# Two-stream hybrid network of conv, state-space, RWKV, attention and gated mixers

A Trainium2 kernel in Tile, and a series of changes to it. Each change is traced through the code, then its result is given.

The kernel runs a token stream and a context stream as Python generators that `weave` interleaves by an estimated clock, `self.now()`. Each weight block that a stream requests passes through `get`: a DMA into `w`, then a split on ScalarE and VectorE into F32R halves `whi` and `wlo`, which TensorE multiplies in three passes, as in `mm3`. In the second phase the context stream leads, and the token stream takes shared blocks from `cache`; `par` interleaves short chains inside a stream, and `ada` runs as side work paced by `self.credit`. Temporaries come from tagged pools (`ta`, `tb` and `tc` with 3 buffers, `td` and `te` with 2, the `st` bank with 1), larger tiles from numbered slots. Tile orders conflicting accesses and hands a slot on once its earlier tile has had its last access.

## The inputs

The reference program's inputs, by name, type and shape:

~~~text
x: float32 [1, 256, 1024]
p: float32 [4, 1, 256, 256]
conv_w_in: float32 [2, 1024, 4096]
conv_k: float32 [2, 3, 1024]
conv_w_out: float32 [2, 1024, 1024]
ssm_w_in: float32 [1, 1024, 2048]
ssm_lam_re: float32 [1, 64, 64]
ssm_lam_im: float32 [1, 64, 64]
ssm_log_dt: float32 [1, 64]
ssm_b_re: float32 [1, 64, 64, 16]
ssm_b_im: float32 [1, 64, 64, 16]
ssm_c_re: float32 [1, 64, 16, 64]
ssm_c_im: float32 [1, 64, 16, 64]
ssm_d: float32 [1, 1024]
ssm_w_glu: float32 [1, 1024, 1024]
ssm_b_glu: float32 [1, 1024]
ssm_w_out: float32 [1, 1024, 1024]
rwkv_mu: float32 [1, 6, 1024]
rwkv_w_rkvz: float32 [1, 4, 1024, 1024]
rwkv_w0: float32 [1, 1024]
rwkv_w1: float32 [1, 1024, 64]
rwkv_w2: float32 [1, 64, 1024]
rwkv_a0: float32 [1, 1024]
rwkv_a1: float32 [1, 1024, 64]
rwkv_a2: float32 [1, 64, 1024]
rwkv_k_k: float32 [1, 1024]
rwkv_k_a: float32 [1, 1024]
rwkv_r_k: float32 [1, 16, 64]
rwkv_lnx_g: float32 [1, 1024]
rwkv_lnx_b: float32 [1, 1024]
rwkv_w_out: float32 [1, 1024, 1024]
ple_proj: float32 [4, 256, 1024]
ple_gate: float32 [4, 1024, 1024]
ln_g: float32 [4, 1024]
ln_b: float32 [4, 1024]
c_2: float32 [1, 1024]
ctx_2: float32 [1, 256, 1024]
c_ctx_2: float32 [1024]
norm_g_2: float32 [2, 3, 1024]
ada_w_2: float32 [2, 1024, 9216]
ada_b_2: float32 [2, 9216]
ffn_w1_2: float32 [2, 2, 1024, 2816]
ffn_w3_2: float32 [2, 2, 1024, 2816]
ffn_w2_2: float32 [2, 2, 2816, 1024]
ab_w_in_2: float32 [1, 1024, 1824]
ab_a_qn_2: float32 [1, 64]
ab_a_kn_2: float32 [1, 64]
ab_b_qn_2: float32 [1, 96]
ab_b_kn_2: float32 [1, 96]
ab_b_kvn_2: float32 [1, 256]
ab_b_wukv_2: float32 [1, 256, 1024]
ab_w_out_2: float32 [1, 1024, 1024]
cd_w_in_2: float32 [1, 1024, 4096]
hgrn_lb_2: float32 [2, 2, 512]
cd_c_gn_2: float32 [1, 64]
cd_d_qn_2: float32 [1, 64]
cd_d_kn_2: float32 [1, 64]
cd_d_rpb_2: float32 [1, 8, 15, 31]
cd_w_out_2: float32 [1, 1024, 1024]
~~~

## The kernel

This version passes the check below. Parts that the changes do not touch are left out, as marked.

~~~python
import itertools
from contextlib import ExitStack
import numpy as np
import concourse.bass as bass
import concourse.tile as tile
from concourse import mybir
F32 = mybir.dt.float32
F32R = mybir.dt.float32r
U8 = mybir.dt.uint8
AF = mybir.ActivationFunctionType
ALU = mybir.AluOpType
AX = mybir.AxisListType
PSUM = bass.MemoryType.PSUM
D = 1024
S = 256
NCH = D // 128
ALPHA = 8 ** 0.25
MAGIC = 12582912.0
TWO_PI = 6.2831853
FFN_PARTS = ((0, 8), (8, 16), (16, 22))
def tiles_of(w, cols):
    return np.stack([w[:, c:c + 128] for c in cols])
# ... lines 23 to 26 left out
def wblocks(w, cols=None, mt=1):
    cols = range(0, w.shape[1], 128) if cols is None else cols
    return blocks(tiles_of(w, cols), mt)
# ... lines 30 to 33 left out
def fcols(v):
    v = np.asarray(v)
    return v.reshape(-1, v.shape[-1] // 128, 128).transpose(2, 0, 1).reshape(128, -1)
def tok(x):
    return np.ascontiguousarray(x.T.reshape(-1, 128, x.shape[0]).transpose(1, 0, 2))
class Cols:
    def __init__(self):
        self.at, self.parts, self.n = {}, [], 0
# ... lines 42 to 46 left out
    def array(self):
        return np.ascontiguousarray(np.concatenate(self.parts, axis=1))
def constants():
# ... lines 50 to 77 left out
    c.add("cos_a", np.tile(ca.T, (2, 1)))
    c.add("sin_a", np.tile(sa.T, (2, 1)))
# ... lines 80 to 108 left out
def pack(inp):
# ... lines 110 to 153 left out
    F = 2816
# ... lines 155 to 175 left out
    two = lambda v: np.tile(np.asarray(v).reshape(-1, 1), (2, 1))
# ... lines 177 to 203 left out
class Stream:
    def __init__(self, net, gen, cache=None, lead=False, shared=()):
        self.net, self.gen, self.cache, self.lead, self.shared = net, gen, cache, lead, shared
        self.ready, self.done, self.req = 0.0, False, None
# ... lines 208 to 216 left out
    def wants_shared(self):
        return isinstance(self.req, tuple) and self.req[0] in self.shared
    def blocked(self):
# ... lines 220 to 223 left out
        return self.req[:2] not in self.cache and not self.other.done
    def step(self):
        if not isinstance(self.req, tuple):
            self.advance(None)
            return
        shared, key = self.wants_shared(), self.req[:2]
        if shared and not self.lead and key in self.cache:
            w = self.cache.pop(key)
        else:
            w = self.net.get(self.req)
            if shared and self.lead:
                self.cache[key] = w
        self.advance(w)
class TensorE:
    def __init__(self, net):
        self.net, self.t = net, net.nc.tensor
    def matmul(self, out, lhsT, rhs, start, stop):
        n = 1
        for d in rhs.shape[1:]:
            n *= d
        self.net.cost += max(n * (1 if rhs.dtype == F32R else 4), 128) / 2400.0
        self.t.matmul(out, lhsT=lhsT, rhs=rhs, start=start, stop=stop)
# ... lines 246 to 248 left out
class Net:
    def __init__(self, tc, ap, pat, cat, es):
# ... lines 251 to 256 left out
        self.pr = self.const.tile([128, ap["params"].shape[1]], F32, name="pr")
        self.xp = self.pool(es, "x", 1)
        self.ctx = self.xp.tile([128, NCH, S], F32, name="ctx")
        self.mod = self.const.tile([128, 2, 72, 2], F32, name="mod")
        self.fixed = {}
        for i, e in enumerate((1e-5, 1e-6, 64e-5, MAGIC, 1.5707963)):
            t = self.const.tile([128, 1], F32, name=f"fixed{i}")
            nc.gpsimd.memset(t, e)
            self.fixed[e] = t
        self.psum = {n: self.pool(es, "p_" + n, b, PSUM) for n, b in (("mm", 3), ("st", 1), ("ca", 2), ("cb", 2))}
        self.ws = self.pool(es, "w_s", 4)
        self.wp = self.pool(es, "w_p", 4)
        self.t1 = self.pool(es, "t1", 3)
        self.slots = self.pool(es, "slots", 1)
        self.few = self.pool(es, "few", 1)
        self.side, self.pace, self.credit = None, 0.0, 0.0
        self.acts = None
        self.chains = 0
    def pool(self, es, name, bufs, space=None):
        kw = dict(name=name, bufs=bufs, reuse_waits="tile")
        if space is not None:
            kw["space"] = space
        return es.enter_context(self.tc.tile_pool(**kw))
    def ps(self, pool="mm"):
        return self.psum[pool].tile([128, 512], F32, name="ps_" + pool)
    def slot(self, i, shape, name, dt=F32):
        return self.slots.tile([128, *shape], dt, name=name, tag=f"s{i}")
    def pair(self, i, j, name):
        return tuple(self.slot(k, [NCH, S], f"{name}_{q}", F32R) for k, q in ((i, "hi"), (j, "lo")))
    def tmp(self, tag, n=S):
        return self.t1.tile([128, n], F32, name=tag, bufs=2 if tag in ("td", "te") else 3)
    def consts(self, group, tile_=None):
        src = self.ap["const_" + group]
        self.cs[group] = self.const.tile([128, src.shape[1]], F32, name="cs_" + group) if tile_ is None else tile_
        self.nc.sync.dma_start(out=self.cs[group], in_=src)
    def c(self, name, n=128, off=0):
        g, k = self.cat[name]
        return self.cs[g][:, k + off:k + off + n]
    def p(self, name, off=0, n=1):
        k = self.pat[name] + off
        return self.pr[:, k:k + n]
    def act(self, out, in_, func, **kw):
        if func == AF.Ln:
            if self.acts != "ln":
                p = self.nc.scalar.preload_act_table_set("natural_log_exp_and_others")
                self.tc.keep_in_program_order(p)
                self.acts = "ln"
                i = self.nc.scalar.activation(out=out, in_=in_, func=func, **kw)
                self.tc.keep_in_program_order(i)
                return
        elif func == AF.Exp:
            self.acts = self.acts or "exp"
        elif func in (AF.Tanh, AF.Silu, AF.Sigmoid, AF.Sin, AF.Gelu_apprx_tanh):
            self.acts = None
        self.nc.scalar.activation(out=out, in_=in_, func=func, **kw)
    def now(self):
        return self.cost + self.idle
    def weave(self, streams, main=None):
        while not (main.done if main else all(s.done for s in streams)):
            live = [s for s in streams if not s.done and not s.blocked()]
            s = next((s for s in live if s.ready <= self.now()), None)
            if s is None:
                self.idle += min(s.ready for s in live) - self.now() + 1e-6
            else:
                s.step()
    def par(self, gens, width):
        todo, live = iter(gens), []
        while True:
            while len(live) < width and (not live or self.chains < 3):
                g = next(todo, None)
                if g is None:
                    break
                live.append([g, 0.0, None])
                self.chains += 1
            if not live:
                return
            c = next((c for c in live if c[1] <= self.now()), None)
            if c is None:
                yield max(min(c[1] for c in live) - self.now(), 0.01)
                continue
            try:
                y = c[0].send(c[2])
            except StopIteration:
                live.remove(c)
                self.chains -= 1
                continue
            c[2] = None
            if isinstance(y, tuple):
                c[2] = yield y
            else:
                c[1] = self.now() + y
    def get(self, req):
        nc = self.nc
        name, i, kc, cols = req
        n = kc * cols
        w = self.ws.tile([128, 1024], F32, name="w")
        hi = self.wp.tile([128, 1024], F32R, name="whi")
        lo = self.wp.tile([128, 1024], F32R, name="wlo")
        nc.sync.dma_start(out=w[:, :n], in_=self.ap[name][i])
        nc.scalar.activation(out=hi[:, :n], in_=w[:, :n], func=AF.Copy)
        nc.vector.tensor_tensor(out=lo[:, :n], in0=w[:, :n], in1=hi[:, :n].bitcast(F32), op=ALU.subtract)
        self.credit = self.credit + self.pace if self.side is not None else 0.0
        while self.side is not None and self.credit >= 1:
            self.credit -= 1
            if next(self.side, 1):
                self.side = None
        r = lambda t: t[:, :n].rearrange("p (k m) -> p k m", k=kc)
        return r(hi), r(lo)
    def split(self, x, hi, lo):
        self.nc.scalar.activation(out=hi, in_=x, func=AF.Copy)
        self.nc.vector.tensor_tensor(out=lo, in0=x, in1=hi.bitcast(F32), op=ALU.subtract)
    def mm3(self, out, w, x, m=0, k0=0, start=True, stop=True):
        T = self.T
        (wh, wl), (xh, xl) = w, x
        kc = wh.shape[1]
        for k in range(kc):
            f = lambda t: t[:, k, m * 128:(m + 1) * 128]
            g = lambda t: t[:, k0 + k, :]
            T.matmul(out, lhsT=f(wh), rhs=g(xh), start=start and k == 0, stop=False)
            T.matmul(out, lhsT=f(wh), rhs=g(xl), start=False, stop=False)
            T.matmul(out, lhsT=f(wl), rhs=g(xh), start=False, stop=stop and k == kc - 1)
    def mm3t(self, out, x, w, t0, k0=0, start=True, stop=True):
        T = self.T
# ... lines 380 to 386 left out
    def linear(self, name, x, take, kc=8, mt=1, tiles=None):
        n = self.ap[name].shape[0]
        for b in range(n):
            if tiles is not None and b not in tiles:
                continue
            w = yield (name, b, kc, mt * 128)
            for m in range(mt):
                ps = self.ps()
                self.mm3(ps[:, :S], w, x, m)
                take(b * mt + m, ps[:, :S])
    def bsum(self, lhsT, src, nch, n=S):
        ps = self.ps("st")
        for k in range(nch):
            self.T.matmul(ps[:, :n], lhsT=lhsT, rhs=src(k), start=k == 0, stop=k == nch - 1)
        return ps[:, :n]
    def rsqrt(self, ms, eps, scale=1.0):
        V = self.nc.vector
        y, t = self.tmp("tc"), self.tmp("tc")
        self.act(y, ms, AF.Ln, bias=self.fixed[eps] if eps else 0.0, scale=scale)
        self.act(y, y, AF.Exp, scale=-0.5)
        self.nc.scalar.activation(out=t, in_=y, func=AF.Square)
        V.scalar_tensor_tensor(out=t, in0=ms, scalar=eps / scale, in1=t, op0=ALU.add, op1=ALU.mult)
        V.scalar_tensor_tensor(out=y, in0=t, scalar=3.0 / scale, in1=y, op0=ALU.subtract, op1=ALU.mult)
        return y
    def load_x(self):
        x = self.xp.tile([128, NCH, S], F32, name="x")
# ... lines 413 to 418 left out
    def first(self):
        X = self.load_x()
        X = yield from self.ple_norm((yield from self.conv(X, 0)), 0)
        X = yield from self.ple_norm((yield from self.ssm(X)), 1, False)
        X = yield from self.ple_norm((yield from self.rwkv(X)), 2)
        self.side, self.pace = self.ada(0, range(3, 9), 12), 0.4
        X = yield from self.ple_norm((yield from self.conv(X, 1)), 3, False)
        self.out_x = X[0]
    def conv(self, X, j):
        nc = self.nc
        x, xs = X
        g = self.pair(2, 3, "g")
        st = {}
        def take(t, ps):
            m, q = divmod(t, 4)
            if q == 0:
                st["cg"] = self.tmp("ta")
                nc.scalar.activation(out=st["cg"], in_=ps, func=AF.Copy)
            elif q == 1:
                u = self.tmp("tb", S + 2)
                nc.gpsimd.memset(u[:, 0:2], 0.0)
                nc.vector.tensor_tensor(out=u[:, 2:], in0=st["cg"], in1=ps, op=ALU.mult)
                c = st["c"] = self.tmp("ta")
                k = lambda i: self.p("conv_k", (j * 3 + i) * NCH + m)
                nc.vector.tensor_scalar(out=c, in0=u[:, 0:S], scalar1=k(0), scalar2=None, op0=ALU.mult)
                nc.vector.scalar_tensor_tensor(out=c, in0=u[:, 1:S + 1], scalar=k(1), in1=c, op0=ALU.mult, op1=ALU.add)
                nc.vector.scalar_tensor_tensor(out=c, in0=u[:, 2:S + 2], scalar=k(2), in1=c, op0=ALU.mult, op1=ALU.add)
            elif q == 2:
                st["z"] = self.tmp("te")
                self.act(st["z"], ps, AF.Silu)
                nc.vector.tensor_tensor(out=st["c"], in0=st["c"], in1=st["z"], op=ALU.mult)
            else:
                c = st["c"]
                nc.vector.tensor_tensor(out=c, in0=c, in1=ps, op=ALU.mult)
                self.split(c, g[0][:, m], g[1][:, m])
# ... lines 454 to 465 left out
    def ple_proj(self, i):
        nc = self.nc
        t = self.slot(9, [2, 2, S], "p_split", F32R)
        ph, pl = t[:, 0], t[:, 1]
        pp = self.slot(10, [NCH, S], "pp")
        for k in range(2):
            pf = self.tmp("te")
            nc.sync.dma_start(out=pf, in_=self.ap["pT"][i][:, k])
            self.split(pf, ph[:, k], pl[:, k])
        yield from self.linear(f"ple_proj{i}", (ph, pl), lambda m, ps: nc.scalar.activation(out=pp[:, m], in_=ps, func=AF.Copy), 2, 4)
        return pp
    def ple_norm(self, R, i, split=True):
        nc = self.nc
        r, rs = R
        pp = yield from self.ple_proj(i)
        def take(m, ps):
            t = self.tmp("ta")
            self.act(t, ps, AF.Tanh, scale=0.5)
            nc.vector.scalar_tensor_tensor(out=t, in0=t, scalar=1.0, in1=pp[:, m], op0=ALU.add, op1=ALU.mult)
# ... lines 485 to 495 left out
        x = self.xp.tile([128, NCH, S], F32, name="x")
# ... lines 497 to 504 left out
    def ssm(self, X):
        nc = self.nc
        x, xs = X
        V, A, T = nc.vector, nc.scalar, self.T
        N = S // 2
        tsh = self.few.tile([128, N], F32, name="tsh", tag="few0")
        self.consts("ssm", tsh)
        t11 = self.slot(11, [2048], "ssm_s11")
        cnt = itertools.count()
        small = lambda: (lambda k: t11[:, k:k + 32])(1024 + 32 * next(cnt))
        tt = lambda o, a, b, op: V.tensor_tensor(out=o, in0=a, in1=b, op=op)
        MUL, ADD, SUB = ALU.mult, ALU.add, ALU.subtract
        half_pi = self.fixed[1.5707963]
        lr, li = self.p("lam_re", n=32), self.p("lam_im", n=32)
        rho, f2 = (self.few.tile([128, 32], F32, name=n) for n in ("rho", "f2"))
        dt, er, f, k = (small() for _ in range(4))
        self.act(dt, self.p("log_dt", n=32), AF.Exp)
        tt(er, lr, dt, MUL)
        self.act(rho, er, AF.Exp)
        tt(f, li, dt, MUL)
        V.tensor_scalar(out=f, in0=f, scalar1=0.15915494309189535, scalar2=None, op0=MUL)
        V.tensor_scalar(out=k, in0=f, scalar1=MAGIC, scalar2=MAGIC, op0=ADD, op1=SUB)
        tt(f, f, k, SUB)
        s1, c1, xr, xi, den, cr, ci, t = (small() for _ in range(8))
        self.act(s1, f, AF.Sin, scale=TWO_PI / 2)
        A.activation(out=c1, in_=f, func=AF.Abs)
        self.act(c1, c1, AF.Sin, scale=-TWO_PI / 2, bias=half_pi)
        tt(xr, s1, s1, MUL)
        tt(xr, xr, rho, MUL)
        V.tensor_scalar(out=t, in0=rho, scalar1=-1.0, scalar2=None, op0=ADD)
        V.scalar_tensor_tensor(out=xr, in0=xr, scalar=-2.0, in1=t, op0=MUL, op1=ADD)
        tt(xi, s1, c1, MUL)
        V.scalar_tensor_tensor(out=xi, in0=xi, scalar=2.0, in1=rho, op0=MUL, op1=MUL)
        tt(den, lr, lr, MUL)
        tt(t, li, li, MUL)
# ... lines 540 to 543 left out
        tt(cr, cr, t, ADD)
        tt(cr, cr, den, MUL)
        tt(ci, xi, lr, MUL)
        tt(t, xr, li, MUL)
        tt(ci, ci, t, SUB)
        tt(ci, ci, den, MUL)
        ar, c2r, c2i = (small() for _ in range(3))
        V.tensor_scalar(out=ar, in0=xr, scalar1=1.0, scalar2=None, op0=ADD)
        tt(c2r, ar, cr, MUL)
        tt(t, xi, ci, MUL)
        tt(c2r, c2r, t, SUB)
        tt(c2i, ar, ci, MUL)
        tt(t, xi, cr, MUL)
        tt(c2i, c2i, t, ADD)
        tt(rho, rho, rho, MUL)
        tt(f2, f, f, ADD)
        V.tensor_scalar(out=k, in0=f2, scalar1=MAGIC, scalar2=MAGIC, op0=ADD, op1=SUB)
        tt(f2, f2, k, SUB)
        sq = lambda i: self.slot(i, [2, 32, 32], f"ssm_s{i}")
        bm, bbar, cm, ca = sq(10), sq(9), sq(13), sq(12)
        btmp = self.slot(8, [1, 32, 32], "ssm_s8")[:, 0]
        bT = [self.slot(2 + i, [2, NCH, 128], f"bT{i}") for i in range(2)]
        gm = t11[:, :1024].rearrange("p (c n) -> p c n", c=NCH)
        for q in range(4):
            nc.sync.dma_start(out=(bm, cm)[q // 2][:, q % 2], in_=self.ap["ssm_bc"][q].rearrange("p (j h) -> p j h", j=32))
        bro = lambda v: v.unsqueeze(2).to_broadcast([128, 32, 32])
        merge = lambda t: t.rearrange("p j h -> p (j h)")
        def complex_mul(out, m, vr, vi):
            tt(out[:, 0], m[:, 0], bro(vr), MUL)
# ... lines 573 to 576 left out
            tt(out[:, 1], out[:, 1], btmp, ADD)
        complex_mul(ca, cm, ar, xi)
        for m_ in (cm, ca):
            A.activation(out=m_[:, 1], in_=m_[:, 1], func=AF.Copy, scale=-1.0)
        for s_, (vr, vi) in enumerate(((cr, ci), (c2r, c2i))):
            complex_mul(bbar, bm, vr, vi)
            for q in range(2):
# ... lines 584 to 614 left out
        def pairs(j):
# ... lines 616 to 639 left out
            for q in range(2):
                V.tensor_tensor_scan(out=w[:, q], data0=rho[:, j:j + 1].to_broadcast([128, N]), data1=w[:, q], initial=0.0, op0=MUL, op1=ADD)
            tt(m1, w, co, MUL)
            tt(m2, w, si, MUL)
# ... lines 644 to 646 left out
            yield 4.0
            if c not in yps:
                yps[c] = self.ps("cb")
            yp = two(yps[c][:, :S])
            for r, cc in ((0, ca), (1, cm)):
                for q in range(2):
                    T.matmul(yp[rows, r], lhsT=cc[:, q, j], rhs=sg[:, q, r:r + N], start=q == 0, stop=r == 1 and q == 1)
                if r == 0:
                    T.matmul(yp[rows, 0], lhsT=gm[:, c, rows], rhs=uc[:, 0, i], start=False, stop=True)
            free.append(q_)
            left[c] -= 1
            if left[c] == 0:
                V.scalar_tensor_tensor(out=halves(y[:, c]), in0=halves(u[:, c]), scalar=self.p("ssm_d", c), in1=two(yps.pop(c)[:, :S]), op0=MUL, op1=ADD)
        yield from self.par((pairs(j) for j in range(32)), 3)
        yield 1.0
# ... lines 662 to 667 left out
        hb = self.few.tile([128, NCH], F32, name="hb")
# ... lines 669 to 678 left out
    HALVES = (slice(0, 64), slice(64, 128))
    def rwkv(self, X):
        nc = self.nc
        x, _ = X
        V, A, T, G = nc.vector, nc.scalar, self.T, nc.gpsimd
        MUL, ADD, SUB = ALU.mult, ALU.add, ALU.subtract
# ... lines 685 to 698 left out
        ka, ka1, hw0, ha0 = (self.few.tile([128, NCH], F32, name=n) for n in ("ka", "ka1", "hw0", "ha0"))
# ... lines 700 to 742 left out
        for q in range(2):
            a, b = (self.slot(2 * q + i, [2048], f"rw_t{2 * q + i}") for i in range(2))
            h = half[:, 1024 * q:1024 * q + 1024]
            s_ = dict(arz=a[:, :1024], p1=[a[:, 1024:1536], a[:, 1536:]], bk=h, bv=self.few.tile([128, S], F32, name=f"bv{q}", tag=f"few{q}"), tag=("ca", "cb")[q])
# ... lines 747 to 752 left out
        def heads(f):
# ... lines 754 to 761 left out
            w2 = self.few.tile([128, 128], F32, name="w2", bufs=2)
# ... lines 763 to 791 left out
            wl = self.few.tile([128, 4], F32, name="wl", bufs=2)
# ... lines 793 to 912 left out
    def ada(self, l, parts, slot):
        nc = self.nc
        cb = self.slot(slot, [2, D], "cond")
        nc.sync.dma_start(out=cb, in_=self.ap["cond"].unsqueeze(0).to_broadcast([128, 2, D]))
        self.act(cb, cb, AF.Silu)
        for i in parts:
            m = self.mod[:, l, i * NCH:(i + 1) * NCH]
            for t in range(NCH):
                w, junk = self.ws.tile([128, D], F32, name="w"), self.ws.tile([128, D], F32, name="w")
                nc.sync.dma_start(out=w, in_=self.ap[f"ada{l}"][i * NCH + t])
                for s, o in ((0, junk), (1, w)):
                    nc.vector.scalar_tensor_tensor(out=o, in0=w, scalar=1.0, in1=cb[:, s], op0=ALU.mult, op1=ALU.mult, accum_out=m[:, t, s:s + 1])
                if t == NCH - 1:
                    nc.vector.tensor_tensor(out=m, in0=m, in1=self.p("ada_b", l * 72 + i * NCH, NCH).unsqueeze(2).to_broadcast([128, NCH, 2]), op=ALU.add)
                yield 0
    def m(self, l, i, k, s):
        return self.mod[:, l, i * NCH + k, s:s + 1]
    def norm_mod(self, l, g, i, x, s):
        nc = self.nc
        sq = self.slot(4 * s + 2, [NCH, S], "sq")
        ga = self.few.tile([128, NCH], F32, name="ga", bufs=2)
        nc.vector.scalar_tensor_tensor(out=ga, in0=self.mod[:, l, (i + 1) * NCH:(i + 2) * NCH, s], scalar=1.0, in1=self.p("norm_g", (l * 3 + g) * NCH, NCH), op0=ALU.add, op1=ALU.mult)
        for k in range(NCH):
            nc.scalar.activation(out=sq[:, k], in_=x[:, k], func=AF.Square)
        yield 2.5
        ms = self.bsum(self.c("mean"), lambda k: sq[:, k], NCH)
        rs = self.rsqrt(ms, 1e-6)
        hi, lo = self.pair(4 * s, 4 * s + 1, f"h{s}")
        for k in range(NCH):
            t = self.tmp("tc")
            sh = self.m(l, i, k, s)
            nc.vector.scalar_tensor_tensor(out=t, in0=x[:, k], scalar=ga[:, k:k + 1], in1=rs, op0=ALU.mult, op1=ALU.mult)
            nc.scalar.activation(out=hi[:, k], in_=t, func=AF.Identity, bias=sh)
            nc.vector.scalar_tensor_tensor(out=lo[:, k], in0=t, scalar=sh, in1=hi[:, k].bitcast(F32), op0=ALU.add, op1=ALU.subtract)
        yield 5.0
        return hi, lo
    def ffn(self, l, h, x, s):
        nc = self.nc
        T = self.T
        g, i = (0, 0) if h == 0 else (2, 6)
        xs = yield from self.norm_mod(l, g, i, x, s)
        gt = self.few.tile([128, NCH], F32, name="gt", bufs=2)
        nc.vector.tensor_scalar(out=gt, in0=self.mod[:, l, (i + 2) * NCH:(i + 3) * NCH, s], scalar1=0.5, scalar2=None, op0=ALU.mult)
        dh, dl = self.pair(4 * s + 2, 4 * s + 3, f"d{s}")
        for j, (m0, m1) in enumerate(FFN_PARTS):
            for m in range(m0, m1):
                w = yield (f"ffn_in{l}{h}", 2 * m, 8, 128)
                ps = self.ps()
                self.mm3(ps[:, :S], w, xs)
                t = self.tmp("td")
                self.act(t, ps[:, :S], AF.Silu)
                w = yield (f"ffn_in{l}{h}", 2 * m + 1, 8, 128)
                ps = self.ps()
                self.mm3(ps[:, :S], w, xs)
                nc.vector.tensor_tensor(out=t, in0=t, in1=ps[:, :S], op=ALU.mult)
                self.split(t, dh[:, m % 8], dl[:, m % 8])
            n = m1 - m0
            yield 0.8
            for mt in range(NCH):
                wh, wl = yield (f"ffn_out{j}{l}{h}", mt, n, 128)
                ps = self.ps()
                for k in range(n):
                    q = (m0 + k) % 8
                    T.matmul(ps[:, :S], lhsT=wh[:, k], rhs=dh[:, q], start=k == 0, stop=False)
                    T.matmul(ps[:, :S], lhsT=wh[:, k], rhs=dl[:, q], start=False, stop=False)
                    T.matmul(ps[:, :S], lhsT=wl[:, k], rhs=dh[:, q], start=False, stop=k == n - 1)
                nc.vector.scalar_tensor_tensor(out=x[:, mt], in0=ps[:, :S], scalar=gt[:, mt:mt + 1], in1=x[:, mt], op0=ALU.mult, op1=ALU.add)
        yield 0.8
    def add_gated(self, l, i, x, s):
        def take(k, ps):
            self.nc.vector.scalar_tensor_tensor(out=x[:, k], in0=ps, scalar=self.m(l, i, k, s), in1=x[:, k], op0=ALU.mult, op1=ALU.add)
        return take
    def head_norm(self, outs, src, mean, gain, kind=None, tag="ca"):
        nc = self.nc
        V = nc.vector
        sq = self.tmp("ta")
        nc.scalar.activation(out=sq, in_=src, func=AF.Square)
        yield 0.5
        ms = self.bsum(mean, lambda _: sq, 1)
        rs = self.rsqrt(ms, 1e-6)
        if kind is None:
            for h, o in outs:
                V.scalar_tensor_tensor(out=o, in0=src[h], scalar=gain[h], in1=rs[h], op0=ALU.mult, op1=ALU.mult)
            return
        t = self.tmp("tb")
        V.scalar_tensor_tensor(out=t, in0=src, scalar=gain, in1=rs, op0=ALU.mult, op1=ALU.mult)
        yield 1.6
        ps = self.ps(tag)
        self.T.matmul(ps[:, :S], lhsT=self.c("rot_" + kind), rhs=t, start=True, stop=True)
        v = self.tmp("tc")
        V.tensor_tensor(out=v, in0=ps[:, :S], in1=self.c("sin_" + kind, S), op=ALU.mult)
        V.tensor_tensor(out=t, in0=t, in1=self.c("cos_" + kind, S), op=ALU.mult)
        for h, o in outs:
            V.tensor_tensor(out=o, in0=t[h], in1=v[h], op=ALU.add)
    def head_tile(self, name, b, xs, outs, mean, gain, kind, tag):
        w = yield (name, b, 8, 128)
        ps = self.ps(tag)
        self.mm3(ps[:, :S], w, xs)
        yield from self.head_norm(outs, ps[:, :S], mean, gain, kind, tag)
    def soft(self, q, k, nk, scale, pf, pt, qt, bias=None):
        nc = self.nc
        V, A, T = nc.vector, nc.scalar, self.T
        kc = nk // 128
        qs = slice(qt * 128, qt * 128 + 128)
        p = pf.pop(0)
        if bias is not None:
            nc.sync.dma_start(out=p[:, :S], in_=bias)
# ... lines 1020 to 1022 left out
        mx, nb, sm = (self.few.tile([128, 1], F32, name=n, bufs=6) for n in ("mx", "nb", "sm"))
# ... lines 1024 to 1038 left out
        pf.append(p)
    def attend(self, tiles, nk, pf, slots, done):
        left, pts = {}, {}
        def chain(t, qt, e):
# ... lines 1043 to 1057 left out
    def ab_shared(self):
        kava = self.slot(9, [1536], "kava")
        ka = kava[:, :1024].rearrange("p (e t) -> p e t", e=2)
        self.nc.gpsimd.memset(ka, 0.0)
        kb = [self.slot(10 + i, [4, 2 * S], f"kb{i}") for i in range(2)]
        p = self.slot(13, [4, 2 * S], "p")
        return dict(ka=ka, va=kava[:, 1024:].rearrange("p (c n) -> p c n", c=4), kb=lambda h: kb[h // 4][:, h % 4], vb=self.slot(12, [4, 512], "vb"),
                    kvs=self.slot(8, [2, 2, 2, S], "kvs", F32R), p=[p[:, i] for i in range(4)])
    def mixer_ab(self, sh, l, x, s):
        nc = self.nc
        V, A, T = nc.vector, nc.scalar, self.T
        xs = yield from self.norm_mod(l, 1, 3, x, s)
        at = slice(s * S, s * S + S)
        kind = (lambda k: k) if s == 0 else (lambda k: None)
        tag = ("ca", "cb")[s]
        every = slice(0, 128)
        t_ = self.slot(4 * s + 2, [7, S], "qa")
        qa, kv, kr = t_[:, 0:4], t_[:, 4:6], t_[:, 6]
        qb = self.slot(4 * s + 3, [8, S], "qb")
        kvs = sh["kvs"][:, s, 0], sh["kvs"][:, s, 1]
        yield from self.linear("ab_in", xs, lambda t, ps: A.activation(out=kv[:, t] if t < 2 else kr, in_=ps, func=AF.Copy), tiles=range(0, 3))
        def latent():
            sq = [qb[:, j] for j in range(2)]
            for j in range(2):
                A.activation(out=sq[j], in_=kv[:, j], func=AF.Square)
            yield 0.8
            ms = self.bsum(self.c("mean"), lambda j: sq[j], 2)
            rs = self.rsqrt(ms, 1e-6, 4.0)
            for j in range(2):
                V.scalar_tensor_tensor(out=kv[:, j], in0=kv[:, j], scalar=self.p("b_kvn", j), in1=rs, op0=ALU.mult, op1=ALU.mult)
                self.split(kv[:, j], kvs[0][:, j], kvs[1][:, j])
            yield 2.5
        def values():
            w = yield ("ab_in", 4, 8, 128)
            ps = self.ps()
            self.mm3(ps[:, :S], w, xs)
            w = self.tmp("te")
            A.activation(out=w, in_=ps[:, :S], func=AF.Copy)
            yield 0.6
# ... lines 1097 to 1100 left out
        tile_a = lambda b, outs, gain: self.head_tile("ab_in", b, xs, outs, self.c("bdmean"), self.p(gain), kind("a"), tag)
        first = [latent(), tile_a(3, [(h, sh["ka"][h, e, at]) for e, h in enumerate(self.HALVES)], "a_kn"), values()]
        first += [tile_a(5 + t, [(every, qa[:, t])], "a_qn") for t in range(4)]
        yield from self.par(first, 2)
        w = yield ("ab_uv", 0, 2, 512)
        for tk in range(2):
            ps = self.ps()
            self.mm3t(ps, kvs, w, tk * 128)
            A.activation(out=sh["vb"][:, 2 * s + tk], in_=ps, func=AF.Copy)
        uk = {}
        def key(h):
            if h % 4 == 0:
                uk[0] = yield ("ab_uk", h // 4, 2, 512)
            ps = self.ps(tag)
            self.mm3(ps[:, :S], uk[0], kvs, h % 4)
            t = sh["kb"](h)[:, at]
            V.tensor_tensor(out=t, in0=kr, in1=ps[:, :S], op=ALU.add)
            yield from self.head_norm([(every, t)], t, self.c("b96"), self.p("b_kn"), kind("b"), tag)
        yield from self.par((key(h) for h in range(8)), 2)
        yield from self.par((self.head_tile("ab_in", 9 + h, xs, [(every, qb[:, h])], self.c("b96"), self.p("b_qn"), kind("b"), tag) for h in range(8)), 2)
        yield 1.5
        ks, c0, nk = slice(s * S, 2 * S), 2 * s, (2 - s) * S
        tiles = []
        for t in range(4):
            tiles.append((lambda e, t=t: qa[:, t], lambda e: sh["ka"][:, e, ks], lambda e, c: sh["va"][:, c0 + c, self.HALVES[e]], 64 ** -0.5, None))
        for t in range(4):
            tiles.append((lambda e, t=t: qb[:, 2 * t + e], lambda e, t=t: sh["kb"](2 * t + e)[:, ks], lambda e, c, t=t: sh["vb"][:, c0 + c, 64 * (2 * t + e):64 * (2 * t + e) + 64], 96 ** -0.5, None))
        o = [qa[:, t] for t in range(4)] + [qb[:, 2 * t] for t in range(4)]
        yield from self.par(self.attend(tiles, nk, sh["p"], (4 * s, 4 * s + 1), lambda t, ps: A.activation(out=o[t], in_=ps, func=AF.Copy)), 2)
        os_ = self.pair(4 * s, 4 * s + 1, f"o{s}")
        for t in range(NCH):
# ... lines 1132 to 1135 left out
    def cd_shared(self):
        V, A = self.nc.vector, self.nc.scalar
        f = [self.slot(8 + i, [4, 2 * S], f"f{i}") for i in range(2)]
        vv = [self.slot(10 + i, [2, 1024], f"vv{i}") for i in range(2)]
        misc = self.slot(13, [2048], "misc")
        sc = misc[:, :1024].rearrange("p (d c e n) -> p d c e n", d=2, c=4, e=2)
        self.nc.gpsimd.memset(sc, 0.0)
        sm = self.few.tile([128, 5, 8], F32, name="lower")
        mx, l0, l1, fa, fb = (sm[:, i] for i in range(5))
        tt = lambda o, a, b, op: V.tensor_tensor(out=o, in0=a, in1=b, op=op)
        p0, p1 = self.p("lb", 0, 8), self.p("lb", 8, 8)
        tt(mx, p0, p1, ALU.max)
        tt(l0, p0, mx, ALU.subtract)
        tt(l1, p1, mx, ALU.subtract)
        self.act(l0, l0, AF.Exp)
        self.act(l1, l1, AF.Exp)
        tt(mx, l0, l1, ALU.add)
        V.reciprocal(out=mx, in_=mx)
        tt(l0, l0, mx, ALU.mult)
        tt(l1, l1, mx, ALU.mult)
        V.tensor_scalar(out=fb, in0=l0, scalar1=0.5, scalar2=None, op0=ALU.mult)
        tt(fa, l1, fb, ALU.add)
        w = misc[:, 1024:].rearrange("p (q c t) -> p q c t", q=2, c=2)
        return dict(f=f, vv=lambda tk: vv[tk // 2][:, tk % 2], dk=self.slot(12, [4, 2 * S], "dk"), sc=sc, fa=fa, fb=fb, qf=w[:, 0], qb=w[:, 1])
    def cd_in(self, sh, xs, s):
        nc = self.nc
        V, A = nc.vector, nc.scalar
# ... lines 1163 to 1178 left out
    def cd_ctx(self, sh, l):
        nc = self.nc
        V, A, T = nc.vector, nc.scalar, self.T
        MUL = ALU.mult
        xs = yield from self.norm_mod(l, 1, 3, self.ctx, 1)
        yield from self.cd_in(sh, xs, 1)
        hd = self.HALVES
        def one(c, d):
            w, wk = self.tmp("ta"), self.tmp("tb")
            fx = sh["f"][d][:, c, S:]
            if d == 0:
                V.memset(w[:, S - 1:S], 1.0)
                V.tensor_tensor_scan(out=w[:, 0:S - 1][:, ::-1], data0=fx[:, 1:S][:, ::-1], data1=fx[:, 1:S][:, ::-1], initial=1.0, op0=MUL, op1=ALU.bypass)
            else:
                V.memset(w[:, 0:1], 1.0)
                V.tensor_tensor_scan(out=w[:, 1:S], data0=fx[:, 0:S - 1], data1=fx[:, 0:S - 1], initial=1.0, op0=MUL, op1=ALU.bypass)
            V.scalar_tensor_tensor(out=w, in0=fx, scalar=1.0, in1=w, op0=ALU.subtract, op1=MUL)
            yield 1.2
            ps = self.ps("cb")
            for h in range(2):
                T.transpose(ps[:, h * 128:h * 128 + 128], w[:, h * 128:h * 128 + 128], self.c("ident"))
            A.activation(out=wk, in_=ps[:, :S], func=AF.Copy, scale=-1.0)
            yield 0.7
            ps = self.ps("cb")
            for e in range(2):
                for h in range(2):
                    T.matmul(ps[hd[e], :64], lhsT=wk[:, h * 128 + 64 * e:h * 128 + 64 * e + 64], rhs=sh["vv"](2 + h)[:, 128 * c + 64 * e:128 * c + 64 * e + 64], start=h == 0, stop=h == 1)
            for e in range(2):
                A.activation(out=sh["sc"][hd[e], d, c, e], in_=ps[hd[e], :64], func=AF.Copy)
        yield from self.par((one(c, d) for c in range(4) for d in range(2)), 2)
    def mixer_cd(self, sh, l, x):
        nc = self.nc
        V, A, T, G = nc.vector, nc.scalar, self.T, nc.gpsimd
        MUL, ADD = ALU.mult, ALU.add
# ... lines 1213 to 1228 left out
        def hgrn():
            for c2 in range(2):
# ... lines 1231 to 1236 left out
                def operands(lv):
                    kl = kls[:, lv % 2]
                    if lv < 0:
                        for e in range(2):
                            tt(kl[hd[e], :, e], qf[hd[e]], qb[hd[e]], ADD)
                        return kl, qx
                    b = 1 << lv
                    half = lambda t, r: t.rearrange("p c (n r b) -> p c n r b", r=2, b=b)[:, :, :, r]
                    ql = pq[:, 2 + lv % 2].rearrange("p (c t) -> p c t", c=2)
                    tt(half(ql, 1), half(qx, 1), half(pf, 1), MUL)
                    tt(half(ql, 0), half(qx, 0), half(pb, 0), MUL)
                    for e in range(2):
                        for r, s_ in ((0, qf), (1, qb)):
                            A.activation(out=half(kl[:, :, e], r)[hd[e]], in_=half(s_, r)[hd[e]], func=AF.Copy)
                    n = S // (2 * b)
                    bc = lambda t, r, i: half(t, r)[:, :, :, i:i + 1].to_broadcast([128, 2, n, b])
                    tt(half(qf, 0), half(qf, 0), bc(pf, 1, b - 1), MUL)
                    tt(half(qb, 1), half(qb, 1), bc(pb, 0, 0), MUL)
                    tt(half(pf, 1), half(pf, 1), bc(pf, 0, b - 1), MUL)
                    tt(half(pb, 0), half(pb, 0), bc(pb, 1, 0), MUL)
                    return kl, ql
                ops = operands(-1)
                for lv in range(-1, 8):
                    yield 1.5
                    kl, ql = ops
                    pss = []
                    for cc in range(2):
                        ps = self.ps()
                        for e in range(2):
                            for h in range(2):
                                o = 1 - h if lv == 7 else h
                                T.matmul(ps[:, (2 * e + h) * 128:(2 * e + h) * 128 + 128], lhsT=kl[:, cc, e, h * 128:h * 128 + 128], rhs=ql[:, cc, o * 128:o * 128 + 128], start=True, stop=True)
                        pss.append(ps.rearrange("p (g t) -> p g t", g=4))
                    if lv < 7:
# ... lines 1271 to 1277 left out
                for cc in range(2):
                    c = 2 * c2 + cc
                    o = self.ps()
                    qs = [self.tmp("te") for d in range(2)]
                    for d, pr in ((0, pf), (1, pb)):
                        tt(qs[d], qx[:, cc], pr[:, cc], MUL)
                    for e in range(2):
                        ve = slice(128 * c + 64 * e, 128 * c + 64 * e + 64)
                        for d in range(2):
                            T.matmul(o[hd[e], :S], lhsT=sh["sc"][:, d, c, e], rhs=qs[d], start=d == 0, stop=False)
                        for t in range(2):
                            for h in range(2):
                                T.matmul(o[hd[e], t * 128:t * 128 + 128], lhsT=vv(h)[:, ve], rhs=at[:, int(t != h), cc, 2 * e + h], start=False, stop=t == 1 and h == 1)
                    ot = self.tmp("tb")
                    yield from self.head_norm([(slice(0, 128), ot)], o[:, :S], self.c("bdmean"), self.p("c_gn"))
                    tt(ot, ot, gate[:, c], MUL)
                    self.split(ot, os_[0][:, c], os_[1][:, c])
            free.extend([pq[:, 2], pq[:, 3]])
        free = [pq[:, 0], pq[:, 1]]
        def take(t, ps):
            o = self.tmp("te")
            A.activation(out=o, in_=ps, func=AF.Copy)
            self.split(o, os_[0][:, 4 + t], os_[1][:, 4 + t])
# ... lines 1301 to 1305 left out
        yield 0.8
def program(tc, ap, out, pat, cat):
    nc = tc.nc
    with ExitStack() as es:
        n = Net(tc, ap, pat, cat, es)
        nc.sync.dma_start(out=n.pr, in_=ap["params"])
        g = pat["gains"]
        nc.vector.tensor_scalar(out=n.pr[:, g:], in0=n.pr[:, g:], scalar1=-0.5, scalar2=None, op0=ALU.mult)
        nc.vector.tensor_scalar(out=n.p("b_kvn", 0, 2), in0=n.p("b_kvn", 0, 2), scalar1=4.0, scalar2=None, op0=ALU.mult)
        n.consts("base")
        n.side, n.pace = n.ada(0, range(3), 4), 0.38
        X = Stream(n, n.first())
        nc.sync.dma_start(out=n.ctx, in_=ap["ctxT"])
        while n.side is not None:
            X.step()
        C = Stream(n, n.ffn(0, 0, n.ctx, 1))
        n.weave([X, C], X)
        x = n.out_x
        n.consts("second")
        n.pace = 0.6
        cache = {}
        def tokens():
            yield from n.ffn(0, 0, x, 0)
            yield from n.mixer_ab(ab, 0, x, 0)
            yield from n.ffn(0, 1, x, 0)
            yield from n.ffn(1, 0, x, 0)
            yield from n.mixer_cd(n.cd, 1, x)
            yield from n.ffn(1, 1, x, 0)
        def context():
            yield from n.mixer_ab(ab, 0, n.ctx, 1)
            n.side, n.pace = n.ada(1, range(9), 13), 0.7
            yield from n.ffn(0, 1, n.ctx, 1)
            yield from n.ffn(1, 0, n.ctx, 1)
            n.cd = n.cd_shared()
            yield from n.cd_ctx(n.cd, 1)
        ab = n.ab_shared()
        shared = ("ab_in", "ab_uk", "ab_uv", "cd_f", "cd_v", "cd_k") + tuple(f"ffn_{p}{l}{h}" for l, h in ((0, 1), (1, 0)) for p in ("in", "out0", "out1", "out2"))
        X = Stream(n, tokens(), cache, False, shared)
        while n.side is not None:
            X.step()
        C = Stream(n, context(), cache, True, shared)
        C.other, X.other = X, C
        n.weave([C, X])
        nc.sync.dma_start(out=out, in_=x)
def kernel(**inputs):
    import concourse.bacc as bacc
    from concourse.bass_utils import run_bass_kernel_spmd
    packed, pat, cat = pack(inputs)
    nc = bacc.Bacc("TRN2", target_bir_lowering=False, num_devices=1)
    arrays = {f"in_{k}_dram": np.ascontiguousarray(v) for k, v in packed.items()}
    ap = {k: nc.dram_tensor(f"in_{k}_dram", v.shape, mybir.dt.from_np(v.dtype), kind="ExternalInput").ap() for k, v in packed.items()}
    out = nc.dram_tensor("out_0_dram", (128, NCH, S), F32, kind="ExternalOutput").ap()
    with tile.TileContext(nc) as tc:
        program(tc, ap, out, pat, cat)
    r = run_bass_kernel_spmd(nc, [arrays], core_ids=[0])
    got = r.results[0]["out_0_dram"]
    return np.ascontiguousarray(np.asarray(got).transpose(2, 1, 0).reshape(1, S, D))
~~~

## The check

Each version is built for the chip and then run in the instruction-level simulator with its race detector on. The run must end, and the outputs must be finite and agree with the reference within bounds. A version can fail by a data race (a PSUM bank conflict among them), a semaphore race, a deadlock, NaN or inf, wrong values, a read of memory that it has not written, or a refusal by the build. The simulator fills memory that was never written with NaN and refuses most reads of bytes that still belong to an earlier tile. Tile gives a tile its slot at its first write; tiles of one tag take their slots in the order in which the code first writes them, while other ready work may be reordered; a deadlock over slots is found when the kernel is built.

## Change 1, to the kernel above

This one passes the check and is taken as given; a later change starts from it.

~~~diff
--- before.py
+++ after.py
@@ -338,7 +338,6 @@
                 y = c[0].send(c[2])
             except StopIteration:
                 live.remove(c)
-                self.chains -= 1
                 continue
             c[2] = None
             if isinstance(y, tuple):
@@ -355,7 +354,7 @@
         nc.sync.dma_start(out=w[:, :n], in_=self.ap[name][i])
         nc.scalar.activation(out=hi[:, :n], in_=w[:, :n], func=AF.Copy)
         nc.vector.tensor_tensor(out=lo[:, :n], in0=w[:, :n], in1=hi[:, :n].bitcast(F32), op=ALU.subtract)
-        self.credit = self.credit + self.pace if self.side is not None else 0.0
+        self.credit += self.pace
         while self.side is not None and self.credit >= 1:
             self.credit -= 1
             if next(self.side, 1):
@@ -401,7 +400,7 @@
         return ps[:, :n]
     def rsqrt(self, ms, eps, scale=1.0):
         V = self.nc.vector
-        y, t = self.tmp("tc"), self.tmp("tc")
+        y, t = self.tmp("tc"), self.tmp("ta")
         self.act(y, ms, AF.Ln, bias=self.fixed[eps] if eps else 0.0, scale=scale)
         self.act(y, y, AF.Exp, scale=-0.5)
         self.nc.scalar.activation(out=t, in_=y, func=AF.Square)
@@ -438,7 +437,7 @@
                 u = self.tmp("tb", S + 2)
                 nc.gpsimd.memset(u[:, 0:2], 0.0)
                 nc.vector.tensor_tensor(out=u[:, 2:], in0=st["cg"], in1=ps, op=ALU.mult)
-                c = st["c"] = self.tmp("ta")
+                c = st["c"] = self.tmp("tc")
                 k = lambda i: self.p("conv_k", (j * 3 + i) * NCH + m)
                 nc.vector.tensor_scalar(out=c, in0=u[:, 0:S], scalar1=k(0), scalar2=None, op0=ALU.mult)
                 nc.vector.scalar_tensor_tensor(out=c, in0=u[:, 1:S + 1], scalar=k(1), in1=c, op0=ALU.mult, op1=ALU.add)
~~~

## Change 2, on top of change 1

~~~diff
--- before.py
+++ after.py
@@ -271,7 +271,6 @@
         self.few = self.pool(es, "few", 1)
         self.side, self.pace, self.credit = None, 0.0, 0.0
         self.acts = None
-        self.chains = 0
     def pool(self, es, name, bufs, space=None):
         kw = dict(name=name, bufs=bufs, reuse_waits="tile")
         if space is not None:
@@ -322,12 +321,11 @@
     def par(self, gens, width):
         todo, live = iter(gens), []
         while True:
-            while len(live) < width and (not live or self.chains < 3):
+            while len(live) < width:
                 g = next(todo, None)
                 if g is None:
                     break
                 live.append([g, 0.0, None])
-                self.chains += 1
             if not live:
                 return
             c = next((c for c in live if c[1] <= self.now()), None)
@@ -443,7 +441,7 @@
                 nc.vector.scalar_tensor_tensor(out=c, in0=u[:, 1:S + 1], scalar=k(1), in1=c, op0=ALU.mult, op1=ALU.add)
                 nc.vector.scalar_tensor_tensor(out=c, in0=u[:, 2:S + 2], scalar=k(2), in1=c, op0=ALU.mult, op1=ALU.add)
             elif q == 2:
-                st["z"] = self.tmp("te")
+                st["z"] = self.tmp("td")
                 self.act(st["z"], ps, AF.Silu)
                 nc.vector.tensor_tensor(out=st["c"], in0=st["c"], in1=st["z"], op=ALU.mult)
             else:
@@ -468,7 +466,7 @@
         ph, pl = t[:, 0], t[:, 1]
         pp = self.slot(10, [NCH, S], "pp")
         for k in range(2):
-            pf = self.tmp("te")
+            pf = self.tmp("td")
             nc.sync.dma_start(out=pf, in_=self.ap["pT"][i][:, k])
             self.split(pf, ph[:, k], pl[:, k])
         yield from self.linear(f"ple_proj{i}", (ph, pl), lambda m, ps: nc.scalar.activation(out=pp[:, m], in_=ps, func=AF.Copy), 2, 4)
@@ -515,7 +513,7 @@
         MUL, ADD, SUB = ALU.mult, ALU.add, ALU.subtract
         half_pi = self.fixed[1.5707963]
         lr, li = self.p("lam_re", n=32), self.p("lam_im", n=32)
-        rho, f2 = (self.few.tile([128, 32], F32, name=n) for n in ("rho", "f2"))
+        rho, f2 = (t11[:, k:k + 32] for k in (1920, 1952))
         dt, er, f, k = (small() for _ in range(4))
         self.act(dt, self.p("log_dt", n=32), AF.Exp)
         tt(er, lr, dt, MUL)
@@ -650,8 +648,7 @@
             for r, cc in ((0, ca), (1, cm)):
                 for q in range(2):
                     T.matmul(yp[rows, r], lhsT=cc[:, q, j], rhs=sg[:, q, r:r + N], start=q == 0, stop=r == 1 and q == 1)
-                if r == 0:
-                    T.matmul(yp[rows, 0], lhsT=gm[:, c, rows], rhs=uc[:, 0, i], start=False, stop=True)
+            T.matmul(yp[rows, 0], lhsT=gm[:, c, rows], rhs=uc[:, 0, i], start=False, stop=True)
             free.append(q_)
             left[c] -= 1
             if left[c] == 0:
@@ -938,7 +935,7 @@
         rs = self.rsqrt(ms, 1e-6)
         hi, lo = self.pair(4 * s, 4 * s + 1, f"h{s}")
         for k in range(NCH):
-            t = self.tmp("tc")
+            t = self.tmp("tb")
             sh = self.m(l, i, k, s)
             nc.vector.scalar_tensor_tensor(out=t, in0=x[:, k], scalar=ga[:, k:k + 1], in1=rs, op0=ALU.mult, op1=ALU.mult)
             nc.scalar.activation(out=hi[:, k], in_=t, func=AF.Identity, bias=sh)
@@ -998,7 +995,7 @@
         yield 1.6
         ps = self.ps(tag)
         self.T.matmul(ps[:, :S], lhsT=self.c("rot_" + kind), rhs=t, start=True, stop=True)
-        v = self.tmp("tc")
+        v = self.tmp("td")
         V.tensor_tensor(out=v, in0=ps[:, :S], in1=self.c("sin_" + kind, S), op=ALU.mult)
         V.tensor_tensor(out=t, in0=t, in1=self.c("cos_" + kind, S), op=ALU.mult)
         for h, o in outs:
@@ -1076,7 +1073,7 @@
         kvs = sh["kvs"][:, s, 0], sh["kvs"][:, s, 1]
         yield from self.linear("ab_in", xs, lambda t, ps: A.activation(out=kv[:, t] if t < 2 else kr, in_=ps, func=AF.Copy), tiles=range(0, 3))
         def latent():
-            sq = [qb[:, j] for j in range(2)]
+            sq = [self.tmp("ta") for j in range(2)]
             for j in range(2):
                 A.activation(out=sq[j], in_=kv[:, j], func=AF.Square)
             yield 0.8
@@ -1112,9 +1109,9 @@
                 uk[0] = yield ("ab_uk", h // 4, 2, 512)
             ps = self.ps(tag)
             self.mm3(ps[:, :S], uk[0], kvs, h % 4)
-            t = sh["kb"](h)[:, at]
+            t = self.tmp("te")
             V.tensor_tensor(out=t, in0=kr, in1=ps[:, :S], op=ALU.add)
-            yield from self.head_norm([(every, t)], t, self.c("b96"), self.p("b_kn"), kind("b"), tag)
+            yield from self.head_norm([(every, sh["kb"](h)[:, at])], t, self.c("b96"), self.p("b_kn"), kind("b"), tag)
         yield from self.par((key(h) for h in range(8)), 2)
         yield from self.par((self.head_tile("ab_in", 9 + h, xs, [(every, qb[:, h])], self.c("b96"), self.p("b_qn"), kind("b"), tag) for h in range(8)), 2)
         yield 1.5
@@ -1287,7 +1284,7 @@
                         for t in range(2):
                             for h in range(2):
                                 T.matmul(o[hd[e], t * 128:t * 128 + 128], lhsT=vv(h)[:, ve], rhs=at[:, int(t != h), cc, 2 * e + h], start=False, stop=t == 1 and h == 1)
-                    ot = self.tmp("tb")
+                    ot = self.tmp("te")
                     yield from self.head_norm([(slice(0, 128), ot)], o[:, :S], self.c("bdmean"), self.p("c_gn"))
                     tt(ot, ot, gate[:, c], MUL)
                     self.split(ot, os_[0][:, c], os_[1][:, c])
@@ -1322,9 +1319,14 @@
         x = n.out_x
         n.consts("second")
         n.pace = 0.6
+        X = Stream(n, n.ffn(0, 0, x, 0))
+        while n.side is not None:
+            X.step()
+        first = X.gen
         cache = {}
         def tokens():
-            yield from n.ffn(0, 0, x, 0)
+            yield X.req
+            yield from first
             yield from n.mixer_ab(ab, 0, x, 0)
             yield from n.ffn(0, 1, x, 0)
             yield from n.ffn(1, 0, x, 0)
@@ -1337,12 +1339,10 @@
             yield from n.ffn(1, 0, n.ctx, 1)
             n.cd = n.cd_shared()
             yield from n.cd_ctx(n.cd, 1)
+        shared = ("ab_in", "ab_uk", "ab_uv", "cd_f", "cd_v", "cd_k") + tuple(f"ffn_{p}{l}{h}" for l, h in ((0, 1), (1, 0)) for p in ("in", "out0", "out1", "out2"))
         ab = n.ab_shared()
-        shared = ("ab_in", "ab_uk", "ab_uv", "cd_f", "cd_v", "cd_k") + tuple(f"ffn_{p}{l}{h}" for l, h in ((0, 1), (1, 0)) for p in ("in", "out0", "out1", "out2"))
+        C = Stream(n, context(), cache, True, shared)
         X = Stream(n, tokens(), cache, False, shared)
-        while n.side is not None:
-            X.step()
-        C = Stream(n, context(), cache, True, shared)
         C.other, X.other = X, C
         n.weave([C, X])
         nc.sync.dma_start(out=out, in_=x)
~~~

It removes the `self.chains` cap, moves several temporaries to other tags, puts `rho` and `f2` in `t11`, issues the `gm` matmul after the `r` loop, and restructures `tokens`. Two things are to be checked: whether the `gm` matmul still accumulates onto `yp[rows, 0]`, and whether uncapped `key` chains can always release their `te` tiles given the order of `ta` first writes in `head_norm` and `rsqrt`.

`yps[c]` is one `[128, 512]` F32 tile, 2 KiB, so `yp[rows, 0]` and `yp[rows, 1]` share a bank. `start=q == 0` fires for `r == 1` before the `r == 0` sum has stopped. By the PSUM page of the Trainium skill, that clears the written bits of the whole bank on those partitions, and the `gm` matmul with `start=False` overwrites its sum. This fault shows at run time; slots are settled earlier, when the kernel is built.

`te` has 2 buffers. C's last key, `h == 7`, writes its sum into one and waits out `yield 0.5`. X's `par` issues two keys in one go: the first sum takes the other `te`, the second waits, and with it its square in `ta`. Six matmuls cost 0.64, so X's first key resumes: `bsum` takes the only `st` bank, and `rsqrt` wants `t` in `ta`, behind the waiting square. Without `t` that `te` and the bank stay held; C's `bsum` needs the bank, so the other `te` stays. The circle closes.

Verdict: it deadlocks.

Result: the version deadlocked.

~~~text
DeadlockException: Deadlock detected!
Tile whi_16896 (needed by I-16899, InstActivation from kernel.py::353) is waiting for a slot of tag 'whi' (without tag= or offset=, a tile's tag is its name) of pool 'w_p' (bufs=4); all of that tag's slots are held by whi_16356, whi_16469, whi_16602, whi_16719.
Tile w_17243 (needed by I-17246, InstDMACopy from kernel.py::352) is waiting for a slot of tag 'w' (without tag= or offset=, a tile's tag is its name) of pool 'w_s' (bufs=4); all of that tag's slots are held by w_16895, w_16982, w_17069, w_17156.
Tile te_16576 (needed by I-16577, InstTensorTensor from kernel.py::1113) is waiting for a slot of tag 'te' (without tag= or offset=, a tile's tag is its name) of pool 't1' (bufs=2); all of that tag's slots are held by te_16544, te_16565.
[cut]
~~~

## Change 3, to the kernel above

~~~diff
--- before.py
+++ after.py
@@ -1251,9 +1251,9 @@
                     n = S // (2 * b)
                     bc = lambda t, r, i: half(t, r)[:, :, :, i:i + 1].to_broadcast([128, 2, n, b])
                     tt(half(qf, 0), half(qf, 0), bc(pf, 1, b - 1), MUL)
-                    tt(half(qb, 1), half(qb, 1), bc(pb, 0, 0), MUL)
+                    G.tensor_tensor(out=half(qb, 1), in0=half(qb, 1), in1=bc(pb, 0, 0), op=MUL)
                     tt(half(pf, 1), half(pf, 1), bc(pf, 0, b - 1), MUL)
-                    tt(half(pb, 0), half(pb, 0), bc(pb, 1, 0), MUL)
+                    G.tensor_tensor(out=half(pb, 0), in0=half(pb, 0), in1=bc(pb, 1, 0), op=MUL)
                     return kl, ql
                 ops = operands(-1)
                 for lv in range(-1, 8):
@@ -1288,7 +1288,7 @@
                         for t in range(2):
                             for h in range(2):
                                 T.matmul(o[hd[e], t * 128:t * 128 + 128], lhsT=vv(h)[:, ve], rhs=at[:, int(t != h), cc, 2 * e + h], start=False, stop=t == 1 and h == 1)
-                    ot = self.tmp("tb")
+                    ot = self.tmp("te")
                     yield from self.head_norm([(slice(0, 128), ot)], o[:, :S], self.c("bdmean"), self.p("c_gn"))
                     tt(ot, ot, gate[:, c], MUL)
                     self.split(ot, os_[0][:, c], os_[1][:, c])
@@ -1309,20 +1309,18 @@
     with ExitStack() as es:
         n = Net(tc, ap, pat, cat, es)
         nc.sync.dma_start(out=n.pr, in_=ap["params"])
-        g = pat["gains"]
-        nc.vector.tensor_scalar(out=n.pr[:, g:], in0=n.pr[:, g:], scalar1=-0.5, scalar2=None, op0=ALU.mult)
-        nc.vector.tensor_scalar(out=n.p("b_kvn", 0, 2), in0=n.p("b_kvn", 0, 2), scalar1=4.0, scalar2=None, op0=ALU.mult)
         n.consts("base")
-        n.side, n.pace = n.ada(0, range(3), 4), 0.38
+        n.side, n.pace = n.ada(0, range(3), 12), 0.5
         X = Stream(n, n.first())
         nc.sync.dma_start(out=n.ctx, in_=ap["ctxT"])
         while n.side is not None:
             X.step()
+        n.pace = 0.0
         C = Stream(n, n.ffn(0, 0, n.ctx, 1))
         n.weave([X, C], X)
+        n.weave([C])
         x = n.out_x
         n.consts("second")
-        n.pace = 0.6
         cache = {}
         def tokens():
             yield from n.ffn(0, 0, x, 0)
@@ -1338,12 +1336,12 @@
             yield from n.ffn(1, 0, n.ctx, 1)
             n.cd = n.cd_shared()
             yield from n.cd_ctx(n.cd, 1)
+        shared = ("ab_in", "ab_uk", "ab_uv", "cd_f", "cd_v", "cd_k") + tuple(f"ffn_{p}{l}{h}" for l, h in ((0, 1), (1, 0)) for p in ("in", "out0", "out1", "out2"))
+        for _ in n.ada(0, range(3, 9), 13):
+            pass
         ab = n.ab_shared()
-        shared = ("ab_in", "ab_uk", "ab_uv", "cd_f", "cd_v", "cd_k") + tuple(f"ffn_{p}{l}{h}" for l, h in ((0, 1), (1, 0)) for p in ("in", "out0", "out1", "out2"))
+        C = Stream(n, context(), cache, True, shared)
         X = Stream(n, tokens(), cache, False, shared)
-        while n.side is not None:
-            X.step()
-        C = Stream(n, context(), cache, True, shared)
         C.other, X.other = X, C
         n.weave([C, X])
         nc.sync.dma_start(out=out, in_=x)
~~~

It moves two `operands` products to GpSimd and `ot` to `te`, removes the scalings of `n.pr`, and reschedules `ada`, with a direct loop over parts 3 to 8. Two things are to be checked: whether the gains still match the factor that `rsqrt` returns, and whether no unfinished `n.side` still touches `mod` or slot 12's `cond` once the direct loop and `ab_shared` have run.

`rsqrt` starts from y = r, the inverse root. It forms t = (ms + eps / scale) * y * y = 1 / scale, then y = (t - 3 / scale) * y, so it returns -2r at scale 1 and -0.5r at scale 4. The removed lines multiplied `n.pr[:, g:]` by -0.5 and `b_kvn` by a further 4.0; -2 times -0.5r is +r. The diff leaves the packed values as they were, so `latent` now multiplies `kv` by `b_kvn` and -0.5r. `key` adds the product of that latent to `kr`, and `vb` carries the wrong factor straight into the attention output.

`first` sets `self.side` to parts 3 to 8 on slot 12: 48 steps at 0.4 per `get`. The second-phase loop that stepped X until `n.side` was None is gone, so a step left over resumes inside `get` and rewrites `m[:, t, s:s + 1]` without its bias, which is added only at `t == NCH - 1`. That second fault depends on the number of `get` calls. The gain factor does not: both streams run `latent`, and the output is wrong.

Verdict: it gives wrong values.

Result: the version gave wrong values.

~~~text
output 0 (1, 256, 1024): relative error 2.301e+00 (under 2e-2 is asked for); farthest at (0, 99, 827): 52.10306167602539 for -6.685008525848389
~~~

## Change 4, to the kernel above

~~~diff
--- before.py
+++ after.py
@@ -939,7 +939,7 @@
         rs = self.rsqrt(ms, 1e-6)
         hi, lo = self.pair(4 * s, 4 * s + 1, f"h{s}")
         for k in range(NCH):
-            t = self.tmp("tc")
+            t = self.tmp("tb")
             sh = self.m(l, i, k, s)
             nc.vector.scalar_tensor_tensor(out=t, in0=x[:, k], scalar=ga[:, k:k + 1], in1=rs, op0=ALU.mult, op1=ALU.mult)
             nc.scalar.activation(out=hi[:, k], in_=t, func=AF.Identity, bias=sh)
@@ -999,7 +999,7 @@
         yield 1.6
         ps = self.ps(tag)
         self.T.matmul(ps[:, :S], lhsT=self.c("rot_" + kind), rhs=t, start=True, stop=True)
-        v = self.tmp("tc")
+        v = self.tmp("td")
         V.tensor_tensor(out=v, in0=ps[:, :S], in1=self.c("sin_" + kind, S), op=ALU.mult)
         V.tensor_tensor(out=t, in0=t, in1=self.c("cos_" + kind, S), op=ALU.mult)
         for h, o in outs:
@@ -1077,7 +1077,7 @@
         kvs = sh["kvs"][:, s, 0], sh["kvs"][:, s, 1]
         yield from self.linear("ab_in", xs, lambda t, ps: A.activation(out=kv[:, t] if t < 2 else kr, in_=ps, func=AF.Copy), tiles=range(0, 3))
         def latent():
-            sq = [qb[:, j] for j in range(2)]
+            sq = [self.tmp("ta") for j in range(2)]
             for j in range(2):
                 A.activation(out=sq[j], in_=kv[:, j], func=AF.Square)
             yield 0.8
@@ -1113,9 +1113,9 @@
                 uk[0] = yield ("ab_uk", h // 4, 2, 512)
             ps = self.ps(tag)
             self.mm3(ps[:, :S], uk[0], kvs, h % 4)
-            t = sh["kb"](h)[:, at]
+            t = self.tmp("te")
             V.tensor_tensor(out=t, in0=kr, in1=ps[:, :S], op=ALU.add)
-            yield from self.head_norm([(every, t)], t, self.c("b96"), self.p("b_kn"), kind("b"), tag)
+            yield from self.head_norm([(every, sh["kb"](h)[:, at])], t, self.c("b96"), self.p("b_kn"), kind("b"), tag)
         yield from self.par((key(h) for h in range(8)), 2)
         yield from self.par((self.head_tile("ab_in", 9 + h, xs, [(every, qb[:, h])], self.c("b96"), self.p("b_qn"), kind("b"), tag) for h in range(8)), 2)
         yield 1.5
~~~

It moves `norm_mod`'s `t` to tag `tb`, `head_norm`'s `v` to `td`, `latent`'s squares to `ta`, and `key`'s sum from `kb` to a `te` tile. Two things are to be checked: whether `key`'s sums fit the two `te` buffers across `head_norm`'s yields in both streams, and whether `latent`'s two `ta` squares can be released alongside other chains' squares through the single `st` bank.

`te` has 2 buffers. A `key` sum is squared, waits out `yield 0.5`, and has its last read in the `tb` product, or in `o` where `kind` is None. `self.chains < 3` allows three chains over both streams, so two share a `par` and a third sum can wait. Six matmuls of 256 columns cost 0.64, so that `par` resumes its older chain right after the younger's square. To free its `te`, the older chain still needs no temporaries but `st`, `tc` and `tb` ones, ahead of the younger's in each tag.

`latent` holds 2 `ta` squares and `head_norm` 1, against 3 buffers, so a fourth square can wait. A head tile's 24 matmuls cost 2.56, above `latent`'s 0.8, so `par` issues the older `bsum` before the younger's. C stands first in `weave`, and X pops block 2 only after C has issued its `latent` squares; X's own 24 matmuls on that block then outlast C's 0.8, so C's `bsum` comes before that of X's `latent`. The single `st` bank thus goes to a chain whose squares are written; `rsqrt` takes both tiles from `tc`, ends its reads of the bank, and the slots pass on.

Verdict: it passes the check.

Result: the version passed the check.
